# A change to a kernel

A Trainium2 kernel in Tile. Each change is traced through the code before it is run; then its result is given, and at the end why.

## The inputs

From the reference program:

~~~python
D_MODEL = 1024
BATCH = 1
SEQ = 1024
DEPTH = 1
DEC_BATCH = 1
DEC_SEQ = 32
PAST_LEN = 256
CHUNK = 64
N_HEADS = 8
HEAD_DIM = 64
SB_WIDTH = N_HEADS * HEAD_DIM
CONV_WIDTH = 512
CONV_K = 3
PLE_DIM = 256
D_FF = 4 * D_MODEL
Q_BLOCK = 128
EPS = 1e-6
SPLITS = tuple(int(s) for s in np.cumsum([SB_WIDTH, SB_WIDTH, SB_WIDTH, CONV_WIDTH, CONV_WIDTH, CONV_WIDTH, D_MODEL]))
N_PROJ = 3 * SB_WIDTH + 3 * CONV_WIDTH + 2 * D_MODEL
kernel_name = "stick_breaking_shortconv_griffin_step"
_drawn_inputs = setup_inputs
def setup_inputs(seed: int = 0) -> dict:
    key = jax.random.key(seed)
    ks = jax.random.split(key, 24)
    f32 = jnp.float32
    n = lambda k, shape, s: jax.random.normal(k, shape, f32) * s
    return {
        "x_prompt": n(ks[0], (BATCH, SEQ, D_MODEL), 1.0),
        "x_sample": n(ks[1], (DEC_BATCH, DEC_SEQ, D_MODEL), 1.0),
        "p_prompt": n(ks[2], (DEPTH, BATCH, SEQ, PLE_DIM), 1.0),
        "p_sample": n(ks[3], (DEPTH, DEC_BATCH, DEC_SEQ, PLE_DIM), 1.0),
        "cache_k": n(ks[4], (DEPTH, DEC_BATCH, PAST_LEN, N_HEADS, HEAD_DIM), 1.0),
        "cache_v": n(ks[5], (DEPTH, DEC_BATCH, PAST_LEN, N_HEADS, HEAD_DIM), 1.0),
        "cache_conv": n(ks[6], (DEPTH, DEC_BATCH, CONV_K - 1, CONV_WIDTH), 1.0),
        "g_mix": 1.0 + n(ks[7], (DEPTH, D_MODEL), 0.02),
        "w_in": n(ks[8], (DEPTH, D_MODEL, N_PROJ), D_MODEL ** -0.5),
        "conv_w": n(ks[9], (DEPTH, CONV_K, CONV_WIDTH), CONV_K ** -0.5),
        "w_attn_out": n(ks[10], (DEPTH, SB_WIDTH, D_MODEL), SB_WIDTH ** -0.5),
        "w_conv_out": n(ks[11], (DEPTH, CONV_WIDTH, D_MODEL), CONV_WIDTH ** -0.5),
        "w_o": n(ks[12], (DEPTH, D_MODEL, D_MODEL), D_MODEL ** -0.5),
        "g_ffn": 1.0 + n(ks[13], (DEPTH, D_MODEL), 0.02),
        "w_up": n(ks[14], (DEPTH, D_MODEL, D_FF), D_MODEL ** -0.5),
        "w_down": n(ks[15], (DEPTH, D_FF, D_MODEL), D_FF ** -0.5),
        "g_ple": 1.0 + n(ks[16], (DEPTH, D_MODEL), 0.02),
        "w_ple_gate": n(ks[17], (DEPTH, D_MODEL, D_MODEL), D_MODEL ** -0.5),
        "w_ple": n(ks[18], (DEPTH, PLE_DIM, D_MODEL), PLE_DIM ** -0.5),
        "g_final": 1.0 + n(ks[19], (D_MODEL,), 0.02),
    }
def setup_inputs(seed=0):
    import zlib
    import numpy as np
    out = dict(_drawn_inputs(seed))
    spreads = {}
    factors = {'g_ffn': 3.448, 'g_ple': 8.0, 'g_final': 2.839}
    for name, (base, spread) in spreads.items():
        noise = np.random.default_rng([zlib.crc32(name.encode()), seed]).standard_normal(out[name].shape)
        drawn = base * np.exp(spread * noise) if base else spread * noise
        out[name] = __import__('jax').numpy.asarray(drawn.astype(out[name].dtype))
    for name, factor in factors.items():
        out[name] = (out[name] * factor).astype(out[name].dtype)
    return out
~~~

## The kernel

This version passes the check below. Parts that the changes do not touch are left out, as marked.

~~~python
from contextlib import ExitStack
from functools import partial
import concourse.bass as bass
import concourse.tile as tile
from concourse import mybir
from concourse.masks import make_identity
from concourse._compat import with_exitstack
F32 = mybir.dt.float32
F32R = mybir.dt.float32r
AF = mybir.ActivationFunctionType
ALU = mybir.AluOpType
PSUM = bass.MemoryType.PSUM
P = 128
D = 1024
KD = D // P
SEQ = 1024
DEC = 32
T = SEQ + DEC
TT = T // 3
NTT = 3
PAST = 256
NH = 8
HD = 64
SB = 512
CW = 512
PLE = 256
DFF = 4096
NSET_ = DFF // (2 * P)
EPS = 1e-6
HALVES = ("B11", "B21", "B22", "T1", "T2", "T3", "T4")
NBUF = 34
RB = 4
# ... lines 33 to 41 stand in the diff
ORDER = "LSAFBFG"
START = 2.5
MM = {mybir.EngineType.Activation, mybir.EngineType.PE, mybir.EngineType.DVE, mybir.EngineType.Pool}
@with_exitstack
def tile_step(
    ctx: ExitStack,
    tc: tile.TileContext,
    xf, xr_, pT, ckT, cache_v, vecs,
    w_in, w_attn_out, w_conv_out, w_o, w_up, w_down, w_ple_gate, w_ple,
    y_main, y_last, k_out, v_out, v_sample, conv_out,
):
    nc = tc.nc
    cpool = ctx.enter_context(tc.tile_pool(name="cpool", bufs=1))
    bpool = ctx.enter_context(tc.tile_pool(name="bpool", bufs=NBUF))
    wraw = ctx.enter_context(tc.tile_pool(name="wraw", bufs=RB))
    wsp = ctx.enter_context(tc.tile_pool(name="wsp", bufs=2))
    dpool = ctx.enter_context(tc.tile_pool(name="dpool", bufs=1, space=bass.MemoryType.DRAM))
    def blk(name, dt=F32, shape=None):
        return bpool.tile(shape or [P, T], dt, tag="B", name=name)
    ts = [slice(t * TT, (t + 1) * TT) for t in range(NTT)]
    ident = cpool.tile([P, P], F32, name="ident")
    make_identity(nc, ident)
    ones = cpool.tile([P, P], F32, name="ones")
    nc.vector.memset(ones, 1.0)
    eps_t = cpool.tile([P, 1], F32, name="eps_t")
    nc.vector.memset(eps_t, EPS)
    keep = cpool.tile([P, DEC], F32, name="keep")
    drop = cpool.tile([P, DEC], F32, name="drop")
    for m_, a_, b_ in ((keep, 1.0, 0.0), (drop, 0.0, 1.0)):
        nc.gpsimd.memset(m_, a_)
        for p_ in range(4):
            r_ = m_[32 * p_ : 32 * p_ + 32, :]
            nc.gpsimd.affine_select(
                r_, r_, pattern=[[-1, DEC]], compare_op=ALU.is_gt, fill=b_, base=0, channel_multiplier=1
            )
    vecT = cpool.tile([P, 52], F32, name="vecT")
    nc.scalar.dma_start(vecT, vecs)
    gmix, gffn, gple, gfin = (vecT[:, 8 * j : 8 * j + 8] for j in range(4))
    cwT = vecT[:, 32:44]
    ccT = vecT[:, 44:52]
    def raw_w(w, n, kb, name):
        raw = wraw.tile([P, kb, P], F32, tag="raw", name=f"raw_{name}")
        nc.sync.dma_start(raw, w[n])
        return raw
    def load_w(w, n, kb, name, raw=None):
# ... lines 87 to 91 left out
        nc.vector.tensor_tensor(lo, raw, hi.bitcast(F32), op=ALU.subtract)
        return hi, lo
    def gemm(ps, w, c0, xh, xl, cols, order=None):
# ... lines 95 to 98 left out
            nc.tensor.matmul(ps, wh, xh[k][:, cols], start=(k == order[0]), stop=False)
            nc.tensor.matmul(ps, wh, xl[k][:, cols], start=False, stop=False)
            nc.tensor.matmul(ps, wl, xh[k][:, cols], start=False, stop=(k == order[-1]))
    def split(src, name):
        h = blk(f"{name}h", F32R)
        l = blk(f"{name}l", F32R)
        nc.scalar.copy(h, src)
        nc.vector.tensor_tensor(l, src, h.bitcast(F32), op=ALU.subtract)
        return h, l
    TH = T // 2
    TQ = TH // 2
    halves = [slice(0, TH), slice(TH, T)]
    quarters = [slice(t * TQ, (t + 1) * TQ) for t in range(4)]
    oper = {k: [None] * 4 for k in ("B11", "B12", "B21", "B22", "T1", "T2", "T3", "T4")}
    add, sub = ALU.add, ALU.subtract
    dve, pool = nc.vector.tensor_tensor, nc.gpsimd.tensor_tensor
    raws, ws, side = {}, {}, []
    wpool, pools, turn = [None], [], [0]
    spare_ps = []
    def group(name, n=TT):
        if spare_ps:
            return spare_ps.pop(0)[:, :n]
        p_ = pools[turn[0] % len(pools)]
        turn[0] += 1
        return p_.tile([P, 384], F32, tag="g", name=name)[:, :n]
    def operand(k, j):
        oper[k][j] = d = blk(f"{k}_{j}", F32R, [P, 2, TH])
        return d
    def mix(out, a, g, b, op):
        nc.vector.scalar_tensor_tensor(out, a, g, b, op0=ALU.mult, op1=op)
    def part_t(k, j, src):
        d = operand(k, j)
        nc.scalar.copy(d[:, 0, :], src)
        dve(d[:, 1, :], src, d[:, 0, :].bitcast(F32), op=sub)
    def half_w(src, name):
        h = wpool[0].tile([P, 4, P], F32R, tag="sh", name=f"sh{name}", bufs=SHB)
        nc.scalar.copy(h, src)
        l = wpool[0].tile([P, 4, P], F32R, tag="sl", name=f"sl{name}", bufs=SHB)
        dve(l, src, h.bitcast(F32), op=sub)
        return h, l
    def even_odd(w):
        return [tuple(x[:, i::2, :] for x in w) for i in range(2)]
    def fetch_pair(s_, w, n):
        raws[s_] = [raw_w(w, i, KD, f"{s_}_{i - n}") for i in (n, n + 1)]
# ... lines 143 to 151 stand in the diff
            w.update(zip(("A11", "A12"), even_odd(load_w(None, 0, KD, f"{s_}", raw=r1))))
# ... lines 153 to 162 stand in the diff
            if g is not first or s_ not in held_p:
                steps.setdefault(n, []).append(g)
        for n in range(max(at) + 1):
            for f in steps.get(n, ()):
                f()
            yield
    held_p, c11 = {}, {}
    early_raw, early_w = {}, {}
    def early_fetch(s_, w, n):
        early_raw[s_] = raw_w(w, n, KD, f"e{s_}")
    def early_split(s_):
        early_w[s_] = even_odd(load_w(None, 0, KD, f"e{s_}", raw=early_raw.pop(s_)))
    def early_first(s_, t):
        p_ = early_ps[s_, t] = products(f"e{s_}_{t}", ((early_w[s_][0], "B11"),), quarters[t])
        nc.scalar.copy(held_p[s_][:, quarters[t]], p_)
    def early_second(s_, t):
        p_ = early_ps.pop((s_, t))
        products("", ((early_w[s_][1], "B21"),), quarters[t], p_)
        return p_
    early_ps = {}
    def products(name, terms, c, p_=None, ks=range(4), first=None, last=True):
        new = p_ is None if first is None else first
        if p_ is None:
            p_ = group(f"ps_{name}", TQ)
        n = 0
        for (wh, wl), b in terms:
            for k in ks:
                o, z = oper[b][k], last and n == len(ks) * len(terms) - 1
                on = dict(skip_group_check=not (new and last))
                nc.tensor.matmul(p_, wh[:, k, :], o[:, 0, c], start=new and n == 0, stop=False, **on)
                nc.tensor.matmul(p_, wh[:, k, :], o[:, 1, c], start=False, stop=False, **on)
                nc.tensor.matmul(p_, wl[:, k, :], o[:, 0, c], start=False, stop=z, **on)
                n += 1
        return p_
    def seven(s_, m1, m2, last, after=None):
        after = after or {}
        w = ws.pop(s_)
        u2, s5 = ([wpool[0].tile([P, TQ], F32, tag=k, name=f"{k}_{s_}{t}") for t in range(2)] for k in ("u2", "s5"))
        q = [(t, quarters[t], quarters[2 + t]) for t in range(2)]
        x, z = [None] * 2, [None] * 2
        def product(a, b, t, on=None):
            return products(f"{a}{s_}_{t}", ((w[a], b),), quarters[t], on)
        def done(k):
            after.get(k, int)()
        if s_ in held_p:
# ... lines 208 to 212 left out
            for t, a, b in q:
                x[t] = product("S2", "T2", t)
                nc.scalar.copy(u2[t], x[t])
                dve(s5[t], s5[t], p1[t], op=sub)
                yield
        else:
# ... lines 219 to 231 left out
            for t, a, b in q:
                dve(m1[:, a], product("A12", "B21", t), p1[t], op=add)
                yield
            done("11")
        for t, a, b in q:
            product("S3", "T3", t, x[t])
            if s_ in held_p:
                dve(u2[t], u2[t], p1[t], op=add)
            dve(m2[:, b], x[t], s5[t], op=sub)
            yield
        done("22")
        for t, a, b in q:
            product("S4", "B22", t, z[t])
            dve(m1[:, b], u2[t], z[t], op=sub)
            yield
        done("12")
        for t, a, b in q:
            product("A22", "T4", t, x[t])
            if s_ in held_p:
                dve(m2[:, a], x[t], p1[t], op=add)
                last(m2, a)
            else:
                last(m2, a, x[t])
            yield
            if t == 0:
                done("near")
        held_p.pop(s_, None)
        done("21")
    def after(n, *gens):
        for _ in range(n):
            yield
        for g in gens:
            yield from g
    def call(f, *a):
        f(*a)
        yield
    def run(body):
        for _ in body:
            for g in list(side):
                if next(g, g) is g:
                    side.remove(g)
# ... lines 273 to 309 left out
    def parts_x(h, c, fs=(0, 2, 4, 6, 1, 3, 5, 7)):
        for f in fs:
# ... lines 312 to 316 left out
            mix(d[:, 1, c], src, g, d[:, 0, c].bitcast(F32), sub)
    def sums_x():
        x = [dict(x11=xw[0][j][:, 0, :], x21=xw[0][j][:, 1, :], x12=xw[1][j][:, 0, :], x22=xw[1][j][:, 1, :]) for j in range(4)]
        g = [(gmix[:, 2 * j : 2 * j + 1], gmix[:, 2 * j + 1 : 2 * j + 2]) for j in range(4)]
        def scaled_t3(j):
            nc.scalar.activation(x[j]["x12"], x[j]["x12"], AF.Copy, scale=g[j][0])
            mix(x[j]["x22"], x[j]["x22"], g[j][1], x[j]["x12"], sub)
        def t1(j):
            mix(x[j]["x12"], x[j]["x11"], g[j][0], x[j]["x12"], sub)
        def t2(j):
            mix(x[j]["x11"], x[j]["x11"], g[j][0], x[j]["x22"], add)
        def t4(j):
            mix(x[j]["x21"], x[j]["x21"], g[j][1], x[j]["x11"], sub)
# ... lines 330 to 335 left out
        near, far = (0, 1), (2, 3)
        each(scaled_t3, near)
# ... lines 338 to 341 left out
        for k in ("T1", "T3"):
            parts(k, near)
# ... lines 344 to 347 left out
        yield
        yield
        parts("T2", near)
        each(t4, near)
        yield
        parts("T2", far)
        each(t4, far)
        for i in range(3):
            load_rows(i)
        yield
        parts("T4", near)
        yield
        parts("T4", far)
    def spread(r9, dst, q0):
        w = min(3 * P, T - q0 * P)
        pr = tps.tile([P, 512], F32, tag="tp", name="pr")
        for i in range(q0, q0 + 3):
            n = P if i < 8 else DEC
            dg = cpool.tile([P, P], F32, tag="dg", name="dg", bufs=3)
            nc.vector.tensor_scalar(dg, ident, r9[:, i : i + 1], None, op0=ALU.mult)
            nc.tensor.matmul(pr[:, (i - q0) * P : (i - q0) * P + n], ones, dg[:, :n], start=True, stop=True)
        if dst is not None:
            nc.scalar.copy(dst[:, q0 * P : q0 * P + w], pr[:, :w])
        return pr[:, :w]
    def stats_x():
        nc.vector.memset(ssq, 1.0)
        for i in range(9):
            n = P if i < 8 else DEC
            r = rows[i % 3][:n, :]
            nc.scalar.activation(r, r, AF.Square, accum_out=ssq[:n, i : i + 1])
            if i < 6:
                load_rows(i + 3)
            for _ in range(3 if i in (2, 5) else 1):
                yield
        nc.scalar.activation(rst, ssq, AF.Sqrt, bias=eps_t, scale=1.0 / D)
        nc.vector.reciprocal(rst, rst)
        for _ in range(3):
            yield
        for q0 in (0, 3, 6):
            spread(rst, rs, q0)
    gd = dpool.tile([16, P, T], F32, name="gd")
    NSET = DFF // (2 * P)
    NCH = 2
    NP_ = NSET // NCH
# ... lines 392 to 397 stand in the diff
    qd = dpool.tile([4, P, 2, SEQ], F32, name="qd")
    kd = dpool.tile([4, 2, P, SEQ], F32, name="kd")
    vd = dpool.tile([4, 2, P, 8 * P], F32, name="vd")
    cvd = dpool.tile([4, 2, P, T], F32, name="cvd")
    ed = dpool.tile([KD, P, T], F32, name="ed")
    oT = []
    ch, cl = [], []
    st, cst = {}, {}
    qsT, ksT, vsT = ([cpool.tile(sh, F32, name=f"{nm}s{p}") for p in range(4)] for nm, sh in (("q", [P, DEC]), ("k", [P, DEC]), ("v", [P, P])))
    for p_ in range(4):
        nc.gpsimd.memset(vsT[p_], 0.0)
    vlast = cpool.tile([64, 4, 2, 4], F32, name="vlast")
    def feed(units):
        got = {}
        def fetch(upto):
            for i in range(len(units)):
                if i <= upto and i not in got:
                    got[i] = units[i][0]()
        fetch(1)
        w = units[0][1](got[0])
        yield
        for i, (_, _, body, (at, ahead), then) in enumerate(units):
            it, n, last = body(w), 0, i + 1 == len(units)
            while True:
                if n == at:
                    fetch(i + ahead)
                if n == then and not last:
                    w = units[i + 1][1](got[i + 1])
                size = next(it, it)
                if size is it:
                    break
                n += 1
                yield size
    def scaled(m, by=None):
        if by is None:
            dve(m, m, rs, op=ALU.mult)
        else:
            nc.vector.scalar_tensor_tensor(m, m, by, rs, op0=ALU.mult, op1=ALU.mult)
    def keys_or_queries(nm, p, m):
        scaled(m, HD**-0.5 if nm == "q" else None)
        yield
        yield
        d = [qd[p, :, i, :] if nm == "q" else kd[p, i] for i in range(2)]
# ... lines 441 to 444 left out
        if nm == "k":
            nc.sync.dma_start(k_out[p], m)
            for _ in range(4):
# ... lines 448 to 450 left out
        dve(l.bitcast(F32R), l, h.bitcast(F32), op=sub)
        nc.sync.dma_start(d[1], l)
        yield
    def values(p, m):
        scaled(m)
        for _ in range(3):
# ... lines 457 to 460 left out
        dve(dv[:, 1:], m[:, : SEQ - 1], m[:, 1:SEQ], op=sub)
# ... lines 462 to 470 left out
        for q0 in (0, 4):
            pt = tps.tile([P, 4, P], F32, tag="tp", name=f"pt_v{p}_{q0}")
            for i in range(4):
                nc.tensor.transpose(pt[:, i, :], dv[:, (q0 + i) * P : (q0 + i + 1) * P], ident)
            for j in range(2):
                h, src = vs[j][:, q0 : q0 + 4, 0:64], pt[:, :, 64 * j : 64 * j + 64]
                nc.scalar.copy(h, src)
                dve(vs[j][:, q0 : q0 + 4, 64:128], src, h.bitcast(F32), op=sub)
# ... lines 479 to 481 left out
    def conv_in(nb, m):
# ... lines 483 to 488 left out
        nc.sync.dma_start(conv_out[nb, 1], u[:, T - 2 :])
# ... lines 490 to 498 left out
        mix(y[:, 1:], u[:, : T - 1], w1, y[:, 1:], add)
        nc.vector.tensor_scalar(s, e[:, 0:2], w0, None, op0=ALU.mult)
        mix(s, e[:, 1:3], w1, s, add)
        yield
        mix(y[:, 2:], u[:, : T - 2], w0, y[:, 2:], add)
        mix(y[:, SEQ : SEQ + 2], e[:, 2:4], w2, s, add)
        yield
    def conv_gate(nb, m):
# ... lines 507 to 509 left out
        for _ in range(3):
# ... lines 511 to 515 left out
        dve(m.bitcast(F32R), m, h.bitcast(F32), op=sub)
# ... lines 517 to 525 left out
    def follow(nm, n, ms, wait=0):
        gens = []
        for p, m in zip((n, n + 1), ms):
# ... lines 529 to 532 left out
            elif nm == "cc":
                cst["cc", p] = m
                gens.append(call(scaled, m))
            else:
                gens.append({"cx": conv_in, "cb": conv_gate, "g": gate_done}[nm](p, m))
        side.extend([after(wait, gens[0]), after(wait + {"v": 6, "cx": 8, "cb": 7, "g": 3}.get(nm, 1), gens[1])])
    def first_gates():
# ... lines 540 to 548 left out
        for n, (s_, i, t) in enumerate(order):
# ... lines 550 to 564 left out
            if n == 4:
                side.append(sums_x())
            elif n in (6, 7):
                prepare_plain("i1", n - 6)
            elif n == 8:
                fetch_in(2)
                side.append(prepare("i2"))
# ... lines 572 to 574 left out
    def second_parts(a):
# ... lines 576 to 578 left out
        for _ in range(4):
            yield
        for i in range(2):
# ... lines 582 to 584 left out
            mix(d[:, 1, :], r[:, i, :], g, d[:, 0, :].bitcast(F32), sub)
# ... lines 586 to 588 left out
    def gate_group(n, w, sg, t):
        ps, q = group(f"ps_g{n}_{t}", TQ), quarters[t % 2]
# ... lines 591 to 608 left out
    def put(gen, size, count):
        plan.extend([(size, partial(next, gen, None))] * count)
# ... lines 611 to 620 left out
    def plan_gates(ns):
        for n in ns[:-2]:
            i = len(plan)
            hook(i - 32, partial(gate_fetch, n))
            hook(i - 12, partial(gate_split, n))
            for t in range(4):
                put(gate_pieces(n, t), 0.25, 4)
            hook(len(plan), partial(gate_store, n))
        i = len(plan)
        for n in ns[-2:]:
            hook(i - 32, partial(gate_fetch, n))
        hook(i - 12, partial(gate_split, ns[-2]))
        hook(i + 2, partial(gate_split, ns[-1]))
        for c in range(2):
            for j, n in enumerate(ns[-2:]):
                for t in (2 * c, 2 * c + 1):
                    put(gate_pieces(n, t), 0.25, 4)
                    if c:
                        hook(len(plan), partial(p_split, 2 * j + t - 2), partial(conv_part, 2 * j + t - 2))
                if c:
                    hook(len(plan), partial(gate_store, n))
# ... lines 642 to 648 left out
    def p_split(i):
# ... lines 650 to 654 left out
        dve(pl[f][:, c], praw[f][:, c], ph[f][:, c].bitcast(F32), op=sub)
    ew = {}
    def embed_fetch(g):
        raw = ew[g] = wraw.tile([P, 8, P], F32, tag="raw", name=f"raw_pw{g}")
# ... lines 659 to 682 left out
    live = {}
# ... lines 684 to 705 left out
        live[p, j, i] = r, L
# ... lines 707 to 722 left out
    def flip(p, j, i):
        nm = f"{p}{j}{i}"
        r, _ = live.pop((p, j, i))
        c, u = i // 2, i % 2
        if u == 0:
            live["A"] = [[None, None], [None, None]]
            for s_ in range(2):
# ... lines 730 to 732 left out
                for hl in range(2):
                    if nblk == 4:
                        a = blk(f"at{nm}{hl}{s_}", F32R, [P, 4, 256])
                    else:
                        a = apool.tile([P, 2, 256], F32R, tag="A2", name=f"at{nm}{hl}{s_}", bufs=2)
# ... lines 738 to 756 left out
    def gather(p, j, c):
# ... lines 758 to 775 left out
        pending.append(partial(nc.vector.scalar_tensor_tensor, out, av[0:64, :], end, lo, op0=add, op1=add))
# ... lines 777 to 780 left out
    def conv_part(i):
        for j, to in enumerate((ch, cl)):
# ... lines 783 to 785 left out
    full = [slice(0, T)]
# ... lines 787 to 799 left out
    def branch_low(b):
        nm, n = b
        lo = wsp.tile([P, 4, P], F32R, tag="wlo", name=f"wlo_o{nm}{n}")
        dve(lo, fetched[b][0], made[b].bitcast(F32), op=sub)
# ... lines 804 to 815 left out
    def branch_group(b, t):
# ... lines 817 to 819 left out
        made[b, t] = ps = group(f"ps_o{nm}{n}_{t}")
# ... lines 821 to 824 left out
    def merge_add(n, c):
        dve(mg[n][:, c], mg[n][:, c], fetched["a", n][1][:, c], op=add)
# ... lines 827 to 831 left out
    def merge_low(n, c):
        dve(ml[n][:, c], mg[n][:, c], mh[n][:, c].bitcast(F32), op=sub)
# ... lines 834 to 839 left out
    def conv_low(n):
        w = cw[n]
        dve(w[:, 1], fetched["c", n][0], w[:, 0].bitcast(F32), op=sub)
# ... lines 843 to 845 left out
    def conv_pieces(n):
        w = cw.pop(n)
        for c in ts:
            ps = group(f"ps_oc{n}_{c.start}")
# ... lines 850 to 856 left out
    def plan_rest():
# ... lines 858 to 861 left out
        hook(i0 - 40, partial(embed_fetch, 0), partial(embed_fetch, 1))
        hook(i0 - 6, partial(embed_split, 0))
        hook(i0 + 2, partial(embed_split, 1))
        while ne < e_ or nc_ < c_:
# ... lines 866 to 868 left out
            else:
                n = nc_ // 12
                if nc_ % 12 == 0:
                    i = len(plan)
                    hook(i - 28, partial(branch_fetch, ("c", n)))
                    hook(i - 9, partial(conv_high, n))
                    hook(i - 7, partial(conv_low, n))
                    hook(i - 5, partial(conv_gates, n))
                put(cs[n][1], 0.165, 1)
                nc_ += 1
    SEQ_B = [("c", CFILL)]
# ... lines 880 to 889 left out
    def branches():
        seq = SEQ_B
        for i, b in enumerate(seq):
            prev, nxt = seq[i - 1] if i else None, seq[i + 1] if i + 1 < len(seq) else None
            if i + 2 < len(seq):
                branch_fetch(seq[i + 2])
            else:
                wo_fetch(i + 2 - len(seq))
# ... lines 898 to 943 left out
    total = sum(size for size, _ in plan)
# ... lines 945 to 965 left out
    with tc.manual_schedule(engines=MM):
        nc.scalar.preload_act_table_set("sqrt_and_others")
        run(first_gates())
        for s_ in range(2, len(SETS)):
            nm, n = SETS[s_]
            if s_ == 2:
                side.append(after(1, stats_x()))
            elif s_ == 4:
                nc.scalar.preload_act_table_set("sigmoid_and_others")
            if s_ + 1 < len(SETS):
                side.append(prepare(f"i{s_ + 1}", AT_IN))
            else:
                side.extend([after(4, second_parts(0)), after(6, second_parts(1)), after(4, call(hooks_to, -20)), after(10, call(hooks_to, 0))])
            if s_ + 2 < len(SETS):
                side.append(after(5, call(fetch_in, s_ + 2)))
            m = blk(f"m1_i{s_}"), blk(f"m2_i{s_}")
            run(seven(f"i{s_}", *m, copy_of))
# ... lines 983 to 989 left out
        while side:
# ... lines 991 to 1000 left out
    def samples():
# ... lines 1002 to 1008 left out
        s, r = blk("ss", F32, [P, 2, LK]), blk("sr", F32, [P, 2, LK])
# ... lines 1010 to 1019 left out
        for j in range(2):
            pt = turned([P, 4, P], f"pas{j}")
            for a, (s0, n) in enumerate(((0, P), (P, P), (PAST, DEC))):
                nc.tensor.transpose(pt[:n, a, :], s[:, j, s0 : s0 + n], ident)
            at = blk(f"ats{j}", F32, [P, 3, P])
            nc.gpsimd.memset(at[:, 2, :], 0.0)
            nc.scalar.copy(at[:, 0:2, :], pt[:, 0:2, :])
            nc.scalar.copy(at[:DEC, 2, :], pt[:DEC, 2, :])
            ats.append(at)
# ... lines 1029 to 1045 left out
    splits = {}
    for p in range(3):
        for i in range(4):
            splits.setdefault(LAST - 21 + 4 * p + i, []).append((p, slice(264 * i, 264 * i + 264)))
    def spare(n):
        scan, turn, held, new = blocks_at(n - 1), blocks_at(n - 2), blocks_at(n - 3), blocks_at(n)
# ... lines 1052 to 1055 left out
        u += 0.42 * len(splits.get(n - 1, ()))
        return u / 2.93
    def shares():
        base = [spare(n) + 0.25 * (n < 2) for n in range(LAST + 2)]
        lo, hi = -2.0, 2.0
        for _ in range(50):
# ... lines 1062 to 1072 left out
    def split_high(p, c):
# ... lines 1074 to 1077 left out
        split_low.append(partial(dve, ol[p][:, c], oT[p][:, c], oh[p][:, c].bitcast(F32), op=sub))
    with tc.manual_schedule(engines=MM):
        queries(0, 0, 0)
        queries(0, 0, 1)
        for i, m in enumerate(last_m[1]):
            nc.sync.dma_start(gd[last_m[0] + i], m)
        for n in range(LAST + 3):
# ... lines 1085 to 1089 left out
            if n < LAST:
                i = steps[n][2]
                if i % 2 == 0 and n + 4 < LAST:
                    p_, j_, i_ = steps[n + 4]
                    queries(p_, j_, i_ // 2)
                if i == 2 and n + 8 < LAST:
                    keys_values(*steps[n + 8][:2])
            for op in ORDER:
# ... lines 1098 to 1109 left out
                elif op == "F" and n < LAST + 2:
                    done_f += 1
                    fill(share[n] + (share[n + 1] - share[n]) * done_f / nf)
                    if done_f == 1 and n in SAMPLE_AT:
                        next(sample, None)
                elif op == "G" and n >= 3 and steps[n - 3][2] % 2 == 1:
                    p, j, i_ = steps[n - 3]
                    gather(p, j, i_ // 2)
                elif op in "AB" and 2 <= n <= LAST + 1:
                    if op == "A":
                        parts = flip(*steps[n - 2])
                    next(parts, None)
            for p, c in splits.get(n, ()):
# ... lines 1123 to 1130 left out
        split_high(3, slice(768, T))
# ... lines 1132 to 1135 left out
    fpool = wpool[0] = c_mlp.enter_context(tc.tile_pool(name="fpool", bufs=2))
    pools[:] = [gps, gps2, gps2]
    turn[0] = 0
    def row_rms(src, r9, blocks, name, square=False):
        ps = tps.tile([P, 512], F32, tag="tp", name=f"ps_{name}")
        for i in blocks:
            m = P if i < 8 else DEC
            nc.tensor.matmul(ps[:m, i : i + 1], src[:, i * P : i * P + m], ones[:, 0:1], start=True, stop=True)
        b0, b1 = blocks[0], min(8, blocks[-1] + 1)
        for m, a, b in ((P, b0, b1), (DEC, 8, blocks[-1] + 1)):
            if a >= b:
                continue
            if square:
                nc.vector.tensor_scalar(r9[:m, a:b], ps[:m, a:b], 1.0 / D, EPS, op0=ALU.mult, op1=ALU.add)
# ... lines 1150 to 1159 left out
    ssq1 = blk("ssq1")
# ... lines 1161 to 1169 left out
    def sums(j, e, o):
# ... lines 1171 to 1176 left out
        mix(t2, x22, go, t1, ALU.add)
# ... lines 1178 to 1181 left out
    def fetch_t(j, pair):
# ... lines 1183 to 1186 left out
        raw_t[j].update({f"T{2 * pair + i + 1}": t_[:, i, :] for i in range(2)})
    def part_raw(k, j):
        part_t(k, j, raw_t[j][k])
    def fetch_up(s_):
# ... lines 1191 to 1202 left out
    def wo_low(n):
        raw, hi = wo[n]
        lo = wsp.tile([P, KD, P], F32R, tag="wlo", name=f"wlo_wo{n}")
        dve(lo, raw, hi.bitcast(F32), op=sub)
        wo[n] = hi, lo
    def wo_group(n, t, ks, ps=None):
        if ps is None:
            ps = wo[n, t] = group(f"ps_wo{n}_{t}")
# ... lines 1211 to 1215 left out
    def wo_post(n, t):
        dve(xs[n][:, ts[t]], wo.pop((n, t)), xs[n][:, ts[t]], op=add)
    def wo_after(n):
        x1.append(xs[n])
        nc.sync.dma_start(xd[n], xs[n])
        operands(n)
        q = ssq1 if n == 0 else blk(f"sq{n}")
        nc.scalar.square(q, xs[n])
        if n:
            (dve if n == KD - 1 else pool)(ssq1, ssq1, q, op=add)
    def wo_sums(n):
        if n % 2 and n < KD - 1:
            for k, src in sums(n // 2, x1[n - 1], x1[n]).items():
                nc.sync.dma_start(td["T1 T2 T3 T4".split().index(k)][n // 2], src)
    def output_projection():
        for n in range(KD):
            if n + 2 < KD:
                wo_fetch(n + 2)
            else:
                early_up(n + 2 - KD)
            if n + 1 < KD:
                wo_high(n + 1)
            else:
                early_split("u0")
            if n == 0:
                branch_post(("a", KD - 1), 2)
                for t in range(NTT):
                    wo_group(0, t, range(KD - 1))
                merge_add(KD - 1, ts[2])
                merge_high(KD - 1, ts[2])
                merge_low(KD - 1, ts[2])
                wo_low(1)
                for t in range(NTT):
                    wo_group(0, t, [KD - 1], wo[0, t])
                    wo_post(0, t)
                continue
            wo_group(n, 0, range(KD))
            if n > 1:
                wo_post(n - 1, 2)
            if n + 1 < KD:
                wo_low(n + 1)
            wo_after(n - 1)
            wo_group(n, 1, range(KD))
            wo_post(n, 0)
            wo_sums(n - 1)
# ... lines 1261 to 1273 stand in the diff
        for i in range(0, T, 132):
            nc.vector.reciprocal(rs2[:, i : i + 132], rs2[:, i : i + 132])
            yield
    bh, bl = [None] * KD, [None] * KD
    def relu2(m, c, src=None):
        nc.scalar.activation(m[:, c], m[:, c] if src is None else src, AF.Relu)
    def square(m, c):
        nc.scalar.square(m[:, c], m[:, c])
    def mid_sums(s_, m1, m2):
        a, b = halves
        ta, tb = blk(f"ta{s_}", F32, [P, 2, TH]), blk(f"tb{s_}", F32, [P, 2, TH])
        dve(ta[:, 0, :], m1[:, a], m1[:, b], op=sub)
        nc.sync.dma_start(md("T1", s_), ta[:, 0, :])
        dve(m1[:, b], m2[:, b], m1[:, b], op=sub)
        nc.sync.dma_start(md("T3", s_), m1[:, b])
        dve(ta[:, 1, :], m1[:, b], m1[:, a], op=add)
        nc.sync.dma_start(md("T2", s_), ta[:, 1, :])
        yield
        dve(tb[:, 0, :], m2[:, a], ta[:, 1, :], op=sub)
# ... lines 1293 to 1299 stand in the diff
                if i % 2 == 0:
                    pair, out = (blk(f"{c}{i}", F32, [P, 2, TH]) for c in ("pe", "ce"))
                held_p[s_], c11[i] = pair[:, i % 2, :], out[:, i % 2, :]
            for t in range(2):
                if k == "P":
                    early_first(s_, t)
# ... lines 1306 to 1312 stand in the diff
                nc.scalar.square(c11[i], c11[i])
                nc.sync.dma_start(md("B11", i), c11.pop(i))
    def up_set(s_):
        m1, m2 = blk(f"m1_{s_}"), blk(f"m2_{s_}")
        if s_ < NEARLY:
            nc.sync.dma_start(m1[:, halves[0]], md("B11", s_))
        sums_ = mid_sums(s_, m1, m2)
        def done(m, i, c, key):
            square(m, halves[c])
            nc.sync.dma_start(md(key, s_), m[:, halves[c]])
        def c11():
            relu2(m1, halves[0])
            done(m1, 0, 0, "B11")
        def c22():
            relu2(m2, halves[1])
            done(m2, 1, 1, "B22")
        def c12():
            relu2(m1, halves[1])
# ... lines 1331 to 1338 stand in the diff
    )
    ND = NCH * 7 * 4
    dws, opd, mraw, sw, dt_ = {}, {}, {}, {}, {}
    def unit(u):
        c, r = divmod(u, 28)
        i, n2 = divmod(r, 4)
        return c, i, n2
    def quarter_w(to, a, b, c, n2):
        n = 2 * n2 + a
        nc.sync.dma_start(to, w_down[n, b][:, c * NP_ : (c + 1) * NP_, :])
    def fetch_w(u):
        c, i, n2 = unit(u)
        k = SEVEN[i][0]
        raw = dws[u] = wraw.tile([P, NP_, P], F32, tag="raw", name=f"raw_dn{u}")
        a, b = {"P2": (0, 1), "P5": (1, 1), "P4": (1, 1), "P3": (0, 1)}.get(k, (0, 0))
        quarter_w(raw, a, b, c, n2)
        if k == "P5":
            sw[n2] = swp.tile([P, T], F32, tag="sw", name=f"sw{u}")
            quarter_w(sw[n2][:, : NP_ * P].rearrange("p (k n) -> p k n", n=P), 1, 0, c, n2)
        elif k == "P7":
            dws[u] = raw, wraw.tile([P, NP_, P], F32, tag="raw", name=f"raw_dn{u}b")
            quarter_w(dws[u][1], 1, 0, c, n2)
    def sum_w(u):
        c, i, n2 = unit(u)
        k, raw = SEVEN[i][0], dws[u]
        if k in ("P1", "P4", "P2"):
            return
        s = sw[n2][:, : NP_ * P].rearrange("p (k n) -> p k n", n=P)
        if k == "P7":
            dve(raw[0], raw[0], raw[1], op=sub)
            dws[u] = raw[0]
        elif k == "P3":
            dve(raw, s, raw, op=sub)
        else:
            dve(s, s, raw, op=add if k == "P5" else sub)
            dws[u] = s
    def high_w(u):
        hi = wsp.tile([P, NP_, P], F32R, tag="whi", name=f"whi_dn{u}")
        nc.scalar.copy(hi, dws[u])
        dws[u] = dws[u], hi
    def low_w(u):
        raw, hi = dws[u]
        lo = wsp.tile([P, NP_, P], F32R, tag="wlo", name=f"wlo_dn{u}")
        dve(lo, raw, hi.bitcast(F32), op=sub)
# ... lines 1383 to 1394 left out
    def low_mid(v):
        l = blk(f"fl{v}", F32R, [P, 2, TH])
        dve(l, mraw.pop(v), opd[v].bitcast(F32), op=sub)
# ... lines 1398 to 1406 left out
    def settle(n=1):
        for _ in range(min(n, len(later))):
# ... lines 1409 to 1418 left out
    def into_x(c, n, h, src, e):
        (dve if c == NCH - 1 else pool)(src, src, rs2[:, halves[h]], op=ALU.mult)
        def whole():
            dve(e, e, src, op=add)
            if c < NCH - 1:
                nc.sync.dma_start(xe[n][:, halves[h]], e)
            else:
                q = dp.tile([P, TH], F32, tag="q", name=f"q{n}{h}", bufs=2)
                nc.scalar.square(q, e)
                later.insert(0, partial(squares, n, h, q))
        later.append(whole)
    seen = {}
    def squares(n, h, q):
        if not seen:
            seen["ssq2"] = blk("ssq2")
        s2 = seen["ssq2"][:, halves[h]]
        if h in seen:
            dve(s2, s2, q, op=add)
        else:
            nc.vector.tensor_copy(s2, q)
        seen[h] = True
    def norm_late(n, c):
# ... lines 1441 to 1445 left out
        mix(bl[n][:, c], x_, g, bh[n][:, c].bitcast(F32), sub)
    def down_unit(u):
# ... lines 1448 to 1452 left out
        ends = {"P2": (0, 0), "P7": (1, 1), "P4": (1, 0), "P3": (0, 1)}.get(k)
        if ends:
            n, h = 2 * n2 + ends[0], ends[1]
# ... lines 1456 to 1462 left out
        for t in range(2):
            ps = group(f"ps_dn{u}_{t}", TQ)
# ... lines 1465 to 1472 left out
            elif k in ("P2", "P6"):
                dve(d[:, q], ps, held("b1", n2)[:, q], op=add)
            elif k == "P7":
                b6 = held("b6", n2)[:, q]
                dve(d[:, q], ps, held("b5", n2)[:, q], op=add)
                dve(b6, ps, b6, op=add)
            elif k == "P4":
                dve(d[:, q], ps, d[:, q], op=add)
            else:
                dve(d[:, q], d[:, q], ps, op=sub)
            yield
        if k == "P6":
            b5 = held("b5", n2)
            later.append(partial(dve, b5, d, b5, op=sub))
        if ends:
            into_x(c, n, h, d, e)
    tt = [slice(0, 384), slice(384, 768), slice(768, T)]
    PASSES = ((0, 1, 2, 3, 4, 5, 6, 7), (6, 7, 0, 1, 2, 3, 4, 5), (4, 5, 1, 2, 3, 0, 6, 7))
    todo = [(t, n) for t, ns in enumerate(PASSES) for n in ns]
# ... lines 1492 to 1498 left out
    LW = T - 2 * 3 * P
# ... lines 1500 to 1514 left out
    def ple_low(i):
        hi, lo = pws[SPLITS[i][1]]
        dve(lo, praws.pop(i), hi.bitcast(F32), op=sub)
    def embedding(u):
        if u < len(todo):
            t, n = todo[u]
            e = ems[u] = swp.tile([P, T], F32, tag="sw", name=f"em{u}")
# ... lines 1522 to 1534 left out
    def post_b(u):
# ... lines 1536 to 1538 left out
        pool(xx, xx, g, op=add)
    def post_c(u, by=pool):
# ... lines 1541 to 1544 left out
        else:
            q = tile_g(f"pq{u}", t)
            nc.scalar.square(q, xx)
            by(ssq, ssq, q, op=add)
# ... lines 1549 to 1559 left out
    def everywhere(dst, q0):
        w = min(3 * P, T - q0 * P)
        pr = tps.tile([P, 512], F32, tag="tp", name="pr")
        for i, dg in zip(range(q0, q0 + 3), seen["dg"]):
            n = P if i < 8 else DEC
            nc.tensor.matmul(pr[:, (i - q0) * P : (i - q0) * P + n], ones, dg[:, :n], start=True, stop=True)
        nc.scalar.copy(dst[:, q0 * P : q0 * P + w], pr[:, :w])
    def rows_into(ps, src, first, last):
        for i in range(3):
            nc.tensor.matmul(
                ps[:LB, i : i + 1], src[:, i * LB : (i + 1) * LB], ones[:, 0:1], start=first and i == 0, stop=last and i == 2,
                skip_group_check=True,
            )
    def last_rows(ps):
# ... lines 1574 to 1577 left out
        for i in range(3):
# ... lines 1579 to 1583 left out
            nc.tensor.matmul(pr[:, i * LB : (i + 1) * LB], ones[:LB, :], dg[:LB, :LB], start=True, stop=True)
        return pr
    def busy(n):
        ps = tps.tile([P, 512], F32, tag="tp", name="ps_busy")
        for _ in range(n):
            nc.tensor.matmul(ps[:, :P], ones, ones, start=True, stop=True)
    def finish(u):
# ... lines 1591 to 1599 left out
        dve(xx, xx, g_, op=add)
        q = tile_g("ql", 2)
        dve(q, xx, xx, op=ALU.mult)
        ps = tps.tile([P, 512], F32, tag="tp", name="ps_last")
# ... lines 1604 to 1613 left out
        tiles = {}
        for n0, bs in ((0, (1, 2, 3)), (4, POOL_Y), (3, (0, 6, 7))):
            tiles[n0] = y = blk(f"yl{n0}", F32, [P, 3, LW])
            for j, i in enumerate(bs):
# ... lines 1618 to 1622 left out
                else:
                    nc.vector.scalar_tensor_tensor(o, xi, gfin[:, i : i + 1], pr, op0=ALU.mult, op1=ALU.mult)
        nc.sync.dma_start(y_last[:, 0:3, :], tiles[0])
        nc.sync.dma_start(y_last[:, 3:5, :], tiles[4][:, :2, :])
        nc.scalar.dma_start(y_last[:, 5:7, :], tiles[3][:, :2, :])
        nc.sync.dma_start(y_last[:, 7:8, :], tiles[3][:, 2:, :])
    def ple_step(u, split, more=(), turn_=None):
        embedding(u + 1)
        if split is not None:
            ple_fetch(split + 2)
            ple_high(split)
        gate_of(u)
        if turn_:
            diagonals(*turn_)
        posts = POSTS.get(u, (u - 1,))
        if u < 3:
            posts = ()
        for v in posts:
            post_a(v)
        if split is not None:
            ple_low(split)
        for f in more:
            f()
        for v in posts:
            post_b(v)
        for v in CLOSE.get(u, (u - 2,) if u > 6 else ()):
            post_c(v)
    POSTS = {3: (0,), 4: (1, 2), 5: (3, 4), 6: (5,)}
    CLOSE = {4: (0,), 5: (1, 2), 6: (3, 4), 7: (5,)}
    with tc.manual_schedule(engines=MM):
        branches()
        output_projection()
    with tc.manual_schedule(engines=MM):
        def all_t():
            o, e = x1[-1], x1[-2]
            raw_t[KD // 2 - 1] = sums(KD // 2 - 1, e, o)
            yield
            for i, k in enumerate(("T1", "T2", "T3", "T4")):
                for j in (3, 0, 1, 2):
                    part_raw(k, j)
                    if i == 1 and j < 3:
                        fetch_t(j, 1)
                    yield
        for j in range(KD // 2 - 1):
# ... lines 1667 to 1681 stand in the diff
                side.append(after(8, call(fetch_mids, 4, 6), call(high_w, 0), call(low_w, 0), call(fetch_w, 2)))
            run(up_set(s_))
        while side:
            run(range(1))
        c_mlp.close()
        swp = ctx.enter_context(tc.tile_pool(name="swp", bufs=4))
        c_down = ExitStack()
        dp = c_down.enter_context(tc.tile_pool(name="dp", bufs=1))
        x1 += [None] * KD
        LASTP = ND - 4
        for u in range(ND):
            v = u + 4
            if u + 1 < ND:
                high_w(u + 1)
            else:
                ple_high(0)
            if v < ND:
                high_mid(v)
            if u + 2 < ND:
                sum_w(u + 2)
            if u + 1 < ND:
                low_w(u + 1)
            else:
                ple_low(0)
            body = down_unit(u)
            if u + 3 < ND:
                fetch_w(u + 3)
            else:
                ple_fetch(u + 3 - ND)
            if v + 2 < ND:
                fetch_mid(v + 2)
            if u in (LASTP - 14, LASTP - 12):
                later.append(partial(norm_late, (u - LASTP + 14), halves[0]))
            elif u == LASTP:
                nc.scalar.preload_act_table_set("sqrt_and_others")
                later.extend(partial(norm_late, n, halves[0]) for n in (1, 3, 5, 7, 4))
                seen["rs3"], seen["ssq3"] = blk("rs3"), blk("ssq3")
            settle(1 + (u >= LASTP) + (u >= LASTP + 2))
            next(body)
            if v < ND:
                low_mid(v)
            settle(1 + (u >= LASTP))
            for _ in body:
                pass
# ... lines 1726 to 1733 left out
        ple_step(0, 1, (partial(settle, 2),))
        row_rms(seen["ssq2"], r9, range(3), "n2a")
        ple_step(1, 2, (partial(settle, 9), partial(norm_late, 1, far)), (r9, 0))
        everywhere(seen["rs3"], 0)
        ple_step(2, 3, (partial(norm_late, 3, far), partial(norm_late, 5, far)))
# ... lines 1739 to 1742 left out
        ple_step(3, 4, (partial(norm_late, 7, far), partial(norm_late, 0, far)))
        ple_step(4, 5, (partial(norm_late, 2, far),))
        ple_step(5, 6, (partial(norm_late, 4, far),))
        ple_step(6, 7, (partial(norm_late, 6, far),), (r9, 3))
# ... lines 1747 to 1752 left out
        for u in range(8, 24):
            more = []
            for i in {20: (4,), 21: (5,), 22: (1, 2), 23: (3,)}.get(u, ()):
                xi = x1[i][:, lr]
                more.append(partial(nc.scalar.activation, xi, xi, AF.Copy, scale=gfin[:, i : i + 1]))
            for _ in range(1 if u < 19 else 2):
# ... lines 1759 to 1765 left out
            elif u in (12, 19):
                everywhere(seen["rsf"], 3 * t)
                ys.extend(partial(put_y, n, t) for n in range(KD))
        finish(23)
def kernel(**inputs):
# ... lines 1771 to 1778 left out
    def by_feature(v):
        return v.reshape(-1, P).T
# ... lines 1781 to 1783 left out
    data = {
        "xf": x.T.reshape(KD, P, T),
        "xr_": x,
        "pT": p.T.reshape(2, P, T),
# ... lines 1788 to 1797 left out
    outs = {
        "y_main": (KD, P, 2 * 3 * P),
        "y_last": (P, KD, T - 2 * 3 * P),
        "k_out": (4, P, T),
# ... lines 1802 to 1818 left out
    y = _np.concatenate([o["y_main"].reshape(D, -1), o["y_last"].transpose(1, 0, 2)[[5, 0, 1, 2, 3, 4, 6, 7]].reshape(D, -1)], axis=1).T
    k = o["k_out"].reshape(SB, T).T
    v = o["v_out"].reshape(SB, SEQ).T
# ... lines 1822 to 1829 left out
~~~

## The check

Each version is built for the chip and then run in the instruction-level simulator with its race detector on. The run must end, and the outputs must be finite and agree with the reference within bounds. A version can fail by a data race, a semaphore race, a deadlock, NaN or inf, wrong values, a read of memory that it has not written, or a refusal by the build. The simulator fills memory that was never written with NaN and refuses most reads of bytes that still belong to an earlier tile. Tile gives a tile its slot at its first write; tiles of one tag take their slots in the order in which the code first writes them, while other ready work may be reordered; a deadlock over slots is found when the kernel is built.

## Change 1, to the kernel above

~~~diff
--- before.py
+++ after.py
@@ -33,9 +33,9 @@
 EB = 4
 POOL_Y = (4, 5)
 SHB = 4
-AT1 = (5, 4, 6, 8, 10, 12)
+AT1 = (10, 4, 6, 8, 12, 18)
+AT2 = (0, 4, 6, 8, 10, 13)
 NEARLY = 4
-AT2 = (4, 6, 8, 10, 12, 15)
 AT_IN = (4, 8, 10, 12, 14, 18)
 READY = (8, 9, 10, 11, 12, 13)
 CFILL = 4
@@ -143,9 +143,10 @@
     def prepare_plain(s_, i):
         w = load_w(None, 0, KD, f"{s_}_{i}", raw=raws[s_][i])
         ws.setdefault(s_, {}).update(zip(("A21", "A22") if i else ("A11", "A12"), even_odd(w)))
-    def prepare(s_, at=(6, 8, 10, 12, 14, 18)):
+    def prepare(s_, at=(6, 8, 10, 12, 14, 18), by=None):
         r1, r2 = raws.pop(s_)
         a11, a12, a21, a22 = r1[:, 0::2, :], r1[:, 1::2, :], r2[:, 0::2, :], r2[:, 1::2, :]
+        by = by or pool
         s2, s3, s4 = (wpool[0].tile([P, 4, P], F32, tag="s", name=f"s{i}_{s_}", bufs=3) for i in (2, 3, 4))
         w = ws[s_] = {}
         def first():
@@ -153,10 +154,10 @@
         def part(k, src):
             w[k] = half_w(src, f"{k}_{s_}")
         steps = {
-            0: [partial(pool, s3, a11, a21, op=sub)],
-            1: [partial(pool, a21, a21, a22, op=add)],
-            2: [partial(pool, s2, a21, a11, op=sub)],
-            3: [partial(pool, s4, s2, a12, op=sub)],
+            0: [partial(by, s3, a11, a21, op=sub)],
+            1: [partial(by, a21, a21, a22, op=add)],
+            2: [partial(by, s2, a21, a11, op=sub)],
+            3: [partial(by, s4, s2, a12, op=sub)],
         }
         parts = [partial(part, k, x) for k, x in (("S1", a21), ("S2", s2), ("S3", s3), ("S4", s4), ("A22", a22))]
         for n, g in zip(at, [first] + parts):
@@ -392,6 +393,7 @@
     md_ = {(k, c): dpool.tile([NP_, P, T // 2], F32, name=f"md{k}{c}") for k in HALVES for c in range(NCH)}
     def md(k, s_):
         return md_[k, s_ // NP_][s_ % NP_]
+    sqd = dpool.tile([P, T], F32, name="sqd")
     xd = dpool.tile([KD, P, T], F32, name="xd")
     xe = dpool.tile([KD, P, T], F32, name="xe")
     td = [dpool.tile([KD // 2, P, T // 2], F32, name=f"td{k}") for k in range(4)]
@@ -1261,13 +1263,18 @@
             wo_group(n, 2, range(KD))
             wo_post(n, 1)
         wo_post(KD - 1, 2)
+        early_split("u1")
         wo_after(KD - 1)
     def mean_squares():
         nonlocal rs2
+        ss = blk("ssb")
+        nc.sync.dma_start(ss, sqd)
+        for _ in range(8):
+            yield
         rs2 = blk("rs2")
         for c in ts:
             ps = tps.tile([P, 512], F32, tag="tp", name=f"ps_ms{c.start}")[:, :TT]
-            nc.tensor.matmul(ps, ones, ssq1[:, c], start=True, stop=True)
+            nc.tensor.matmul(ps, ones, ss[:, c], start=True, stop=True)
             nc.vector.tensor_scalar(rs2[:, c], ps, 1.0 / D, EPS, op0=ALU.mult, op1=ALU.add)
             yield
             yield
@@ -1293,7 +1300,7 @@
         nc.sync.dma_start(md("T4", s_), tb[:, 0, :])
     def up_early():
         order = [("P", 0), ("P", 1), ("C", 0), ("C", 1), ("P", 2), ("C", 2), ("P", 3), ("C", 3)]
-        splits = {("P", 0): 1, ("C", 1): 2, ("P", 2): 3}
+        splits = {("C", 0): 2, ("C", 1): 3}
         for k, i in order:
             s_ = f"u{i}"
             if k == "P":
@@ -1306,7 +1313,7 @@
                 else:
                     p_ = early_second(s_, t)
                     relu2(c11[i], quarters[t], p_)
-                if t == 0 and (k, i) in splits:
+                if t == 1 and (k, i) in splits:
                     early_split(f"u{splits[k, i]}")
                 yield
             if k == "C":
@@ -1331,8 +1338,15 @@
             square(m1, halves[1])
         def c21():
             done(m2, 1, 0, "B21")
-            next(sums_, None)
-        return seven(f"u{s_}", m1, m2, relu2, {"11": c11, "22": c22, "12": c12, "near": partial(next, sums_), "21": c21})
+            if s_ < NEARLY:
+                next(sums_)
+                side.append(after(1, sums_))
+            else:
+                next(sums_, None)
+        ends = {"11": c11, "22": c22, "12": c12, "21": c21}
+        if s_ >= NEARLY:
+            ends["near"] = partial(next, sums_)
+        return seven(f"u{s_}", m1, m2, relu2, ends)
     SEVEN = (
         ("P1", "A11", "B11"), ("P2", "A12", "B21"), ("P5", "S1", "T1"), ("P6", "S2", "T2"),
         ("P7", "S3", "T3"), ("P4", "A22", "T4"), ("P3", "S4", "B22"),
@@ -1667,15 +1681,18 @@
             fetch_t(j, 0)
         early_up(2)
         early_up(3)
-        side += [all_t(), after(1, call(fetch_up, 0)), after(3, prepare("u0", AT1)), after(7, call(fetch_up, 1))]
+        seq = [4, 0, 5, 1, 6, 2, 7, 3] + list(range(8, NSET))
+        side += [all_t(), after(1, call(fetch_up, seq[0])), after(3, prepare(f"u{seq[0]}", AT1, dve)), after(7, call(fetch_up, seq[1]))]
         run(up_early())
         x1.clear()
-        side.append(after(14, mean_squares()))
-        for s_ in range(NSET):
-            if s_ + 1 < NSET:
-                side.append(prepare(f"u{s_ + 1}", AT2) if s_ + 1 < NEARLY else prepare(f"u{s_ + 1}"))
-            if s_ + 2 < NSET:
-                side.append(after(5, call(fetch_up, s_ + 2)))
+        nc.sync.dma_start(sqd, ssq1)
+        side.append(after(120, mean_squares()))
+        for i_, s_ in enumerate(seq):
+            if i_ + 1 < NSET:
+                nx = f"u{seq[i_ + 1]}"
+                side.append(after(6, prepare(nx, AT2, dve)) if seq[i_ + 1] < NEARLY else prepare(nx))
+            if i_ + 2 < NSET:
+                side.append(after(5, call(fetch_up, seq[i_ + 2])))
             if s_ == NSET - 1:
                 side.append(after(1, call(fetch_w, 0), call(fetch_mids, 0, 4), call(fetch_w, 1)))
                 side.extend(after(5 + 2 * v, call(high_mid, v), call(low_mid, v)) for v in range(4))
~~~

### Trace

**Step 1. The hunks.**
- Constants: `AT1` and `AT2` get new yield positions for the six weight parts.
- `prepare`: a new argument `by` picks the engine of the four sums into `s2`, `s3`, `s4` (tag "s", bufs=3) and `a21` (in place in a "raw" tile).
- New DRAM tile `sqd`, `[P, T]` fp32.
- `output_projection`: `early_split("u1")` is added before `wo_after(KD - 1)`; it uses tags "whi"/"wlo" of `wsp`, bufs=2.
- `mean_squares`: a new "B" tile `ss` is loaded from `sqd`; the matmul reads `ss` in place of `ssq1`.
- `up_early`: splits of u2 and u3 move to `("C", 0)` and `("C", 1)`, at `t == 1`.
- `up_set`: for `s_ < NEARLY`, `mid_sums` starts at "21" and ends on `side`.
- Main loop: sets run in order `seq`; `ssq1` is stored to `sqd`; `mean_squares` is delayed from 14 to 120 trips.

**Step 2. Engine `by`.** `dve` is `nc.vector.tensor_tensor`. Operands are fp32 SBUF views `r1[:, 0::2, :]`, all starting at partition 0, so legal for VectorE. Sums sit at steps 0 to 3. `AT1` puts S1 at 4, S2 at 6, S3 at 8, S4 at 12: each after its sum. `AT2` puts `first` at 0; `setdefault(n, []).append(g)` places it behind the step-0 sum, and it reads only `r1`, which no sum overwrites. It is also skipped when `s_ in held_p`.

**Step 3. `sqd`.** `ssq1` is complete after `wo_after(KD - 1)`, traced in the earlier block. `nc.sync.dma_start(sqd, ssq1)` writes all `[P, T]`; `nc.sync.dma_start(ss, sqd)` is traced 120 trips later. The Trainium skill (DMA: Bandwidth & Descriptors) says a shared queue does not order two such DMAs; the order here comes from Tile's read-after-write tracking on the pool tile `sqd`, as for `md_`, `xd`, `td`. Is `rs2` made in time? It needs 120 + 8 + 6 + 8 = 142 trips; a plain set yields at least 6 times in the printed loops plus its hidden else branch, over 16 sets, and `while side: run(range(1))` drains any rest before `into_x` reads `rs2`.

**Step 4. Early weight slots.** Taking `load_w` to use the `wsp` tags (lines 87 to 91 left out; the sibling `wo_low` and `high_w` use "whi"/"wlo"), first-write order is wo7, u0, u1, then first(u4), u2, u3 in some order.
- u0 takes wo6's slot, u1 takes wo7's. wo7's last readers are `wo_group(7, 2, ...)`, traced before `early_split("u1")`.
- `up_early` trips: P0 = 1, 2; P1 = 3, 4; C0 = 5, 6; C1 = 7, 8; P2 = 9, 10; C2 = 11, 12; P3 = 13, 14; C3 = 15, 16.
- u2 is split in trip 6 after `early_second("u0", 1)`, the last reader of u0. u3 is split in trip 8 after the last reader of u1. `early_w["u2"]` is first read in trip 9, `early_w["u3"]` in trip 13.
- `after(3, prepare(...))`: step n runs in trip n + 4. u4 is not in `held_p`, so `first` runs at step 10, trip 14, on the side after the body. It needs u2's slot, last read in trip 12. Free.

**Step 5. Raw slots, `RB = 4`.** Allocation order: eu0, eu1, eu2, eu3, then `fetch_up(4)` in trip 2 (two tiles), `fetch_up(0)` in trip 8.
- eu0 and eu1 are both consumed before `up_early`, so u4's pair has slots at trip 2.
- `prepare("u4")` pops `raws["u4"]` in trip 4, after the fetch.
- u0's pair needs eu2 (read in trip 6) and eu3 (read in the body of trip 8, before the side). Both released.
- u4's raws are last read by A22 at step 18, trip 22, which is trip 6 of `seven("u4")`. `fetch_up(5)` at `after(5, ...)` is also trip 6; the older generator stands earlier in `side`, so the read is traced first. The DMA is on the sync queue, outside `MM`.

**Step 6. Are the parts of u4 in `w` when `seven` reads them?** `seven("u4")` pops `ws` after trip 16. S1 (trip 8), S2 (10), S3 (12), `first` (14), S4 (16) are present. A22 arrives after local trip 6; the default schedule has the same 18, and A22 is read only in the last two yields. With `SHB = 4`, S1 to S4 fill the four "sh" slots; A22 needs S1's slot, read in the else branch (lines 219 to 231 left out). The old `AT2` and default show A22 placed after S1's use.

**Step 7. The next prepare against the running set.** Tag "s", bufs=3: u4's `s4` is last read in trip 16. `prepare("u0", AT2)` starts at local trip 7, so its sums at 7 to 10 find free slots. "sh" order: u4 A22 (local 6), u0 S1 (11), S2 (13), S3 (15), S4 (17), A22 (20).
- A plain set: seven products times two quarters gives 14 yields if each product yields per quarter; the default `at` reaching 18 fits that, with A22 landing at trip 19 = trip 5 of the next set, and S4 at step 14, trip 15 = trip 1 of the next. The exact count is in left-out lines.
- With 14: u0 S1 at 11 needs u4's S2 slot, long used; S2 at 13 needs S3's (trips 9, 10); S3 at 15 needs S4's (11, 12); S4 at 17 needs A22(u4)'s (13, 14). No forward wait.
- In held set u0, local trips: S1, S2 present at start; S3 after trip 1; S4 after trip 3; A22 after trip 6. A held set runs five products, 10 yields: S3 at 5, S4 at 7, A22 at 9. Each key exists first.
- `prepare("u5")` during u0: its S1 at step 8, local trip 9, follows A22(u0) at 6. A22(u0) needs S1(u0)'s slot, read in trips 1, 2. S1(u5) needs S2(u0)'s, used by trip 4. S2(u5) at step 10 is trip 1 of u5, S3 trip 3, S4 trip 5, A22 trip 9; `first` at step 6 is ready. With products in order A11, S1/S2, A12, S3, S4, A22, S2 is read no earlier than trip 3 unless it leads; that order is left out.
- `prepare("u1")` starts at trip 7 of u5: step 0 writes `s3` in a slot of u5's, all read by trip 5. S1(u1) at 11 follows A22(u5) at 9.
- Raws: u5's pair is read until trip 9 of u5, while `fetch_up(6)` comes in u1; `fetch_up(1)` in u0 trip 6 takes u0's pair, last read in that trip. `prepare("u1")` pops long after.

**Step 8. `mid_sums` for held sets.** At "21", `m1` both halves and `m2[:, b]` are squared, and `done(m2, 1, 0, "B21")` squares `m2[:, a]`. The first part overwrites `m1[:, b]` only; the second reads `m2[:, a]` and `ta`, two trips into the next set. `m1[:, a]` comes from `md("B11", s_)`, written in `up_early`. All other `md` readers come at `s_ == NSET - 1`, still the last entry of `seq`, or later.

**Step 9. "B" slots, `NBUF = 34`.** `held_p` pairs now live up to the eighth set, and `m2`, `ta` linger two trips; `ssq1` is released early and `rs2` is delayed to pay for it. The full total cannot be formed from the printed lines; 16 `oper` tiles, 2 pairs and about 8 working tiles stay under 34.

**Step 10. Weighing.** No printed line gives a certain fault. The possible ones are a slot deadlock on "sh" or "B", then a missing key in the hidden else branch. The riskiest new access is `first` of u4 taking u2's weight slot, closed by `AT1[0] = 10`, which places it at trip 14 after C2's reads in trip 12. The version is expected to pass.

Verdict before the run: it passes the check (chance of passing: 70 in 100).

### Result

The version passed the check. It also gave the right result on a Trainium2 chip.

## Why change 1 passed

A near version deadlocked:

~~~text
DeadlockException: Deadlock detected!
Tile raw_u6_1_10313 (needed by I-10314, InstDMACopy from kernel.py::83) is waiting for a slot of tag 'raw' of pool 'wraw' (bufs=4); all of that tag's slots are held by raw_u1_0_10119, raw_u1_1_10121, raw_u5_1_9871, raw_u6_0_10311.
Tile s4_u1_10228 (needed by I-10280, InstTensorTensor from kernel.py::167) is waiting for a slot of tag 's' of pool 'fpool' (bufs=3); all of that tag's slots are held by s2_u1_10226, s3_u1_10227, s4_u5_10038.
If the tiles on a line above must be live at the same time, raise bufs= for their tag or give some of them another tag.
  line 1824, in kernel: with _tile.TileContext(nc) as tc:
~~~

From that version to this one:

~~~diff
--- before.py
+++ after.py
@@ -35,4 +35,5 @@
 SHB = 4
 AT1 = (10, 4, 6, 8, 12, 18)
+AT2 = (0, 4, 6, 8, 10, 13)
 NEARLY = 4
 AT_IN = (4, 8, 10, 12, 14, 18)
@@ -393,4 +394,5 @@
     def md(k, s_):
         return md_[k, s_ // NP_][s_ % NP_]
+    sqd = dpool.tile([P, T], F32, name="sqd")
     xd = dpool.tile([KD, P, T], F32, name="xd")
     xe = dpool.tile([KD, P, T], F32, name="xe")
@@ -1266,8 +1268,12 @@
     def mean_squares():
         nonlocal rs2
+        ss = blk("ssb")
+        nc.sync.dma_start(ss, sqd)
+        for _ in range(8):
+            yield
         rs2 = blk("rs2")
         for c in ts:
             ps = tps.tile([P, 512], F32, tag="tp", name=f"ps_ms{c.start}")[:, :TT]
-            nc.tensor.matmul(ps, ones, ssq1[:, c], start=True, stop=True)
+            nc.tensor.matmul(ps, ones, ss[:, c], start=True, stop=True)
             nc.vector.tensor_scalar(rs2[:, c], ps, 1.0 / D, EPS, op0=ALU.mult, op1=ALU.add)
             yield
@@ -1680,8 +1686,10 @@
         run(up_early())
         x1.clear()
-        side.append(after(110, mean_squares()))
+        nc.sync.dma_start(sqd, ssq1)
+        side.append(after(120, mean_squares()))
         for i_, s_ in enumerate(seq):
             if i_ + 1 < NSET:
-                side.append(prepare(f"u{seq[i_ + 1]}", by=dve if seq[i_ + 1] < NEARLY else None))
+                nx = f"u{seq[i_ + 1]}"
+                side.append(after(6, prepare(nx, AT2, dve)) if seq[i_ + 1] < NEARLY else prepare(nx))
             if i_ + 2 < NSET:
                 side.append(after(5, call(fetch_up, seq[i_ + 2])))
~~~

The tightest place is tag "s" (`bufs=3`) when a held set is prepared during a plain one. The line that keeps it right is `after(6, prepare(nx, AT2, dve))`.

The near version called `prepare(..., by=dve)` with no delay and the default `at`. With u5 prepared during the held set u0 (10 yields), its S4 part at step 14, trip 15, falls in trip 5 of u5. Undelayed, `prepare("u1")` writes its `s4` at step 3, trip 4, one trip before that read. The message shows it: `s4_u1_10228` waits while `s4_u5_10038` holds a slot. The writer is a VectorE sum; the last reader of u5's `s4` is the `dve(l, src, ...)` in `half_w`, traced later on the same engine under `manual_schedule`, so neither can proceed. The wait of `raw_u6_1_10313` likely follows: `raw_u5_1_9871` is freed only by the A22 part, behind the stuck sum.

With the delay, u1's sums run in trips 7 to 10, after that read. `AT2` brings A22 forward to trip 20, trip 6 of u1, in time for its product at 9.

The kernel before the change had no such delay, but its sums ran on `pool`, so a waiting sum did not block the reader's queue. The rule comes from the code and the message: a tile waits at its first write for a free slot of its tag.

The trace in hindsight. Step 7 decided it: `prepare("u1")` starts at trip 7 of u5, with the "s" slots "all read by trip 5". Recounted: step 14 is trip 15, trip 5 after u0's 10 yields. One line of step 7 is false: `fetch_up(6)` does not come in u1. It is `seq[i_ + 2]` at `i_ = 2`, so it is traced in trip 6 of u5, before the A22 part reads u5's second raw tile in trip 9. The message shows that wait for `raw_u6_1_10313`; in the passing version the DMA, issued by `nc.sync` outside `MM`, waits for the slot until that read.

Step 10 named `first` of u4 as the riskiest access and listed "sh" and "B" as the slot doubts; the near version broke on "s" and "raw".

Steps 3, 4, 6 and 7 rested on left-out lines: the yield counts 14 and 10, the tags of `load_w`, the product order. Step 9's count of 16 `oper` tiles is false: the products read seven keys (`B11`, `B21`, `B22`, `T1` to `T4`) with four tiles each, 28 in all, so "B" is much tighter than the step says. Its "about 8 working tiles" was a guess. The result settles the "sh", "B" and missing-key doubts.

To carry over. When a change reorders sets of different length or moves a producer onto the engine that reads the previous tiles of its tag, count under `manual_schedule` the trip of each first write against the trip of the last read of the tile whose slot it takes; where writer and reader share an engine, the read must be traced first.
